# Prompt attention: two sliding-window score items packed side by side in one pair of PSUM banks, with new score waits and emission order

A Trainium2 kernel in raw Bass, reviewed for correctness before it was run.

## The reference

~~~python
import math
import jax, jax.numpy as jnp
from jax import lax
import numpy as np
D_MODEL = 1024
BATCH = 1
SEQ = 1024
DEPTH = 2
DEC_BATCH = 8
DEC_SEQ = 4
PAST_LEN = 4096
PAGE_SIZE = 128
N_MIXERS = 2
HEAD_DIM = 64
A_HEADS = 12
A_KV_HEADS = 4
A_GROUP = A_HEADS // A_KV_HEADS
WINDOW = 128
BLOCK = 128
W_BUF = min(WINDOW, PAST_LEN)
B_WIDTH = 768
B_GROUPS = 4
B_GROUP_DIM = B_WIDTH // B_GROUPS
CHUNK = 128
X_HEADS = 4
X_WIDTH = X_HEADS * HEAD_DIM
N_MEM = 256
D_FF = 2816
CONV_W = 3
N_A = (DEPTH + 1) // 2
N_B = DEPTH // 2
A_Q = A_HEADS * HEAD_DIM
A_KV = A_KV_HEADS * HEAD_DIM
A_IN = A_Q + 2 * A_KV + X_WIDTH
A_OUT = A_Q + X_WIDTH
B_IN = 2 * B_WIDTH + X_WIDTH
B_OUT = B_WIDTH + X_WIDTH
EPS = 1e-6
NEG = -1e30
kernel_name = 'swa_sink_gmlp_chunk_memattn_convffn_step'
def rms_norm(x, g):
    xf = x.astype(jnp.float32)
    y = xf * lax.rsqrt(jnp.mean(xf * xf, axis=-1, keepdims=True) + EPS)
    return (y * g.astype(jnp.float32)).astype(x.dtype)
def alibi_slopes(n):
    def pow2(m):
        start = 2.0 ** (-8.0 / m)
        return [start ** (i + 1) for i in range(m)]
    p = 2 ** int(math.floor(math.log2(n)))
    s = pow2(p)
    if p < n:
        s = s + pow2(2 * p)[0::2][: n - p]
    return jnp.asarray(s, jnp.float32)
def sink_gqa_attention(q, k, v, dist, valid, slopes, sinks):
    *lead, nq, _, hd = q.shape
    qg = q.reshape(*lead, nq, A_KV_HEADS, A_GROUP, hd)
    s = jnp.einsum('...qhgd,...khd->...hgqk', qg, k).astype(jnp.float32) * (hd ** -0.5)
    s = s - slopes.reshape(A_KV_HEADS, A_GROUP, 1, 1) * dist[..., None, None, :, :]
    s = jnp.where(valid[..., None, None, :, :], s, NEG)
    sink = sinks.astype(jnp.float32).reshape(A_KV_HEADS, A_GROUP, 1, 1)
    m = jnp.maximum(jnp.max(s, axis=-1, keepdims=True), sink)
    e = jnp.exp(s - m)
    p = e / (jnp.sum(e, axis=-1, keepdims=True) + jnp.exp(sink - m))
    o = jnp.einsum('...hgqk,...khd->...qhgd', p.astype(v.dtype), v)
    return o.reshape(*lead, nq, A_HEADS * hd)
def swa_prompt(q, k, v, slopes, sinks):
    n, t = q.shape[:2]
    nb = t // BLOCK
    qb = q.reshape(n, nb, BLOCK, A_HEADS, HEAD_DIM)
    def band(x):
        xb = x.reshape(n, nb, BLOCK, A_KV_HEADS, HEAD_DIM)
        prev = jnp.pad(xb[:, :-1], ((0, 0), (1, 0), (0, 0), (0, 0), (0, 0)))
        return jnp.concatenate([prev, xb], axis=2)
    i = jnp.arange(BLOCK)[:, None]
    j = jnp.arange(2 * BLOCK)[None, :]
    d = i + BLOCK - j
    kpos = jnp.arange(nb)[:, None, None] * BLOCK - BLOCK + j[None]
    valid = (d >= 0) & (d < WINDOW) & (kpos >= 0)
    dist = jnp.broadcast_to(d.astype(jnp.float32), valid.shape)
    o = sink_gqa_attention(qb, band(k), band(v), dist[None], valid[None], slopes, sinks)
    return o.reshape(n, t, A_Q)
def swa_sample(q, k_new, v_new, k_buf, v_buf, slopes, sinks):
    s = q.shape[1]
    k = jnp.concatenate([k_buf, k_new], axis=1)
    v = jnp.concatenate([v_buf, v_new], axis=1)
    i = jnp.arange(s)[:, None]
    j = jnp.arange(W_BUF + s)[None, :]
    d = i + W_BUF - j
    valid = (d >= 0) & (d < WINDOW)
    o = sink_gqa_attention(q, k, v, d.astype(jnp.float32)[None], valid[None], slopes, sinks)
    return o, k[:, -W_BUF:], v[:, -W_BUF:]
def chunk_spatial_gate(u, vn, w_s, b_s):
    n, t, _ = vn.shape
    L = min(t, CHUNK)
    vc = vn.reshape(n, t // L, L, B_GROUPS, B_GROUP_DIM)
    w = jnp.tril(w_s[:, :L, :L])
    mixed = jnp.einsum('gij,ncjgd->ncigd', w, vc) + b_s[:, :L].T[None, None, :, :, None]
    return u * mixed.reshape(n, t, B_WIDTH)
def memory_kv(mem, g, w, kg):
    n, m, _ = mem.shape
    kv = rms_norm(mem, g) @ w
    mk, mv = jnp.split(kv, 2, axis=-1)
    mk = rms_norm(mk.reshape(n, m, X_HEADS, HEAD_DIM), kg)
    return mk, mv.reshape(n, m, X_HEADS, HEAD_DIM)
def memory_attention(q, mk, mv):
    n, t = q.shape[:2]
    s = jnp.einsum('nthd,nmhd->nhtm', q, mk).astype(jnp.float32) * (HEAD_DIM ** -0.5)
    p = jax.nn.softmax(s, axis=-1)
    o = jnp.einsum('nhtm,nmhd->nthd', p.astype(mv.dtype), mv)
    return o.reshape(n, t, X_WIDTH)
def conv_ffn(x, g, w_in, conv_w, conv_b, w_down, prefix):
    t = x.shape[1]
    gu = rms_norm(x, g) @ w_in
    a, up = jnp.split(gu, 2, axis=-1)
    full = jnp.concatenate([prefix, a], axis=1)
    c = conv_b + sum(conv_w[r] * full[:, r:r + t] for r in range(CONV_W))
    y = (jax.nn.silu(c) * up) @ w_down
    return y, full[:, -(CONV_W - 1):]
def run_group(x, p, is_prompt, mem=None, mem_k_in=None, mem_v_in=None,
              win_k_in=None, win_v_in=None, conv_in=None):
    n, t, _ = x.shape
    slopes = alibi_slopes(A_HEADS)
    win_k, win_v, chunk_v, mem_ks, mem_vs, convs = [], [], [], [], [], []
    for i in range(DEPTH):
        if is_prompt:
            mk, mv = memory_kv(mem, p['mem_norm_g'][i], p['w_mem_kv'][i], p['xk_norm'][i])
            mem_ks.append(mk)
            mem_vs.append(mv)
        else:
            mk, mv = mem_k_in[i], mem_v_in[i]
        h = rms_norm(x, p['norm1_g'][i])
        if i % N_MIXERS == 0:
            a = i // N_MIXERS
            z = h @ p['w_in_a'][a]
            q, k, v, xq = jnp.split(z, [A_Q, A_Q + A_KV, A_Q + 2 * A_KV], axis=-1)
            q = rms_norm(q.reshape(n, t, A_HEADS, HEAD_DIM), p['q_norm_a'][a])
            k = rms_norm(k.reshape(n, t, A_KV_HEADS, HEAD_DIM), p['k_norm_a'][a])
            v = v.reshape(n, t, A_KV_HEADS, HEAD_DIM)
            if is_prompt:
                o = swa_prompt(q, k, v, slopes, p['sinks_a'][a])
                nk, nv = k[:, t - W_BUF:], v[:, t - W_BUF:]
            else:
                o, nk, nv = swa_sample(q, k, v, win_k_in[a], win_v_in[a], slopes, p['sinks_a'][a])
            win_k.append(nk)
            win_v.append(nv)
            w_out = p['w_out_a'][a]
        else:
            b = i // N_MIXERS
            z = h @ p['w_in_b'][b]
            uv, xq = z[..., :2 * B_WIDTH], z[..., 2 * B_WIDTH:]
            u, v = jnp.split(jax.nn.gelu(uv, approximate=False), 2, axis=-1)
            vn = rms_norm(v, p['v_norm_b'][b])
            o = chunk_spatial_gate(u, vn, p['w_s_b'][b], p['b_s_b'][b])
            chunk_v.append(vn[:, ((t - 1) // CHUNK) * CHUNK:])
            w_out = p['w_out_b'][b]
        xq = rms_norm(xq.reshape(n, t, X_HEADS, HEAD_DIM), p['xq_norm'][i])
        xo = memory_attention(xq, mk, mv)
        x = x + jnp.concatenate([o, xo], axis=-1) @ w_out
        prefix = jnp.zeros((n, CONV_W - 1, D_FF), x.dtype) if is_prompt else conv_in[i]
        yf, cst = conv_ffn(x, p['norm2_g'][i], p['w_ffn_in'][i], p['conv_w'][i],
                           p['conv_b'][i], p['w_down'][i], prefix)
        convs.append(cst)
        x = x + yf
    return (x, jnp.stack(win_k), jnp.stack(win_v), jnp.stack(chunk_v),
            mem_ks, mem_vs, jnp.stack(convs))
def setup_inputs(seed: int = 0) -> dict:
    key = jax.random.key(seed)
    ks = jax.random.split(key, 32)
    f32 = jnp.float32
    res = (2 * DEPTH) ** -0.5
    def nrm(k, shape, scale):
        return jax.random.normal(k, shape, f32) * scale
    def gain(k, shape):
        return 1.0 + 0.02 * jax.random.normal(k, shape, f32)
    return {
        'x_prompt': nrm(ks[0], (BATCH, SEQ, D_MODEL), 1.0),
        'x_sample': nrm(ks[1], (DEC_BATCH, DEC_SEQ, D_MODEL), 1.0),
        'cache_win_k': nrm(ks[2], (N_A, DEC_BATCH, W_BUF, A_KV_HEADS, HEAD_DIM), 1.0),
        'cache_win_v': nrm(ks[3], (N_A, DEC_BATCH, W_BUF, A_KV_HEADS, HEAD_DIM), 1.0),
        'cache_mem_k': nrm(ks[4], (DEPTH, DEC_BATCH, N_MEM, X_HEADS, HEAD_DIM), 1.0),
        'cache_mem_v': nrm(ks[5], (DEPTH, DEC_BATCH, N_MEM, X_HEADS, HEAD_DIM), 1.0),
        'state_conv': nrm(ks[6], (DEPTH, DEC_BATCH, CONV_W - 1, D_FF), 1.0),
        'mem_prompt': nrm(ks[7], (BATCH, N_MEM, D_MODEL), 1.0),
        'norm1_g': gain(ks[8], (DEPTH, D_MODEL)),
        'norm2_g': gain(ks[9], (DEPTH, D_MODEL)),
        'mem_norm_g': gain(ks[10], (DEPTH, D_MODEL)),
        'w_in_a': nrm(ks[11], (N_A, D_MODEL, A_IN), D_MODEL ** -0.5),
        'q_norm_a': gain(ks[12], (N_A, HEAD_DIM)),
        'k_norm_a': gain(ks[13], (N_A, HEAD_DIM)),
        'sinks_a': nrm(ks[14], (N_A, A_HEADS), 0.5),
        'w_out_a': nrm(ks[15], (N_A, A_OUT, D_MODEL), A_OUT ** -0.5 * res),
        'w_in_b': nrm(ks[16], (N_B, D_MODEL, B_IN), D_MODEL ** -0.5),
        'v_norm_b': gain(ks[17], (N_B, B_WIDTH)),
        'w_s_b': nrm(ks[18], (N_B, B_GROUPS, CHUNK, CHUNK), CHUNK ** -0.5),
        'b_s_b': gain(ks[19], (N_B, B_GROUPS, CHUNK)),
        'w_out_b': nrm(ks[20], (N_B, B_OUT, D_MODEL), B_OUT ** -0.5 * res),
        'w_mem_kv': nrm(ks[21], (DEPTH, D_MODEL, 2 * X_WIDTH), D_MODEL ** -0.5),
        'xq_norm': gain(ks[22], (DEPTH, HEAD_DIM)),
        'xk_norm': gain(ks[23], (DEPTH, HEAD_DIM)),
        'w_ffn_in': nrm(ks[24], (DEPTH, D_MODEL, 2 * D_FF), D_MODEL ** -0.5),
        'conv_w': nrm(ks[25], (DEPTH, CONV_W, D_FF), CONV_W ** -0.5),
        'conv_b': nrm(ks[26], (DEPTH, D_FF), 0.02),
        'w_down': nrm(ks[27], (DEPTH, D_FF, D_MODEL), D_FF ** -0.5 * res),
    }
def reference(x_prompt, x_sample, cache_win_k, cache_win_v, cache_mem_k, cache_mem_v,
              state_conv, mem_prompt, norm1_g, norm2_g, mem_norm_g, w_in_a, q_norm_a,
              k_norm_a, sinks_a, w_out_a, w_in_b, v_norm_b, w_s_b, b_s_b, w_out_b,
              w_mem_kv, xq_norm, xk_norm, w_ffn_in, conv_w, conv_b, w_down):
    p = dict(norm1_g=norm1_g, norm2_g=norm2_g, mem_norm_g=mem_norm_g, w_in_a=w_in_a,
             q_norm_a=q_norm_a, k_norm_a=k_norm_a, sinks_a=sinks_a, w_out_a=w_out_a,
             w_in_b=w_in_b, v_norm_b=v_norm_b, w_s_b=w_s_b, b_s_b=b_s_b, w_out_b=w_out_b,
             w_mem_kv=w_mem_kv, xq_norm=xq_norm, xk_norm=xk_norm, w_ffn_in=w_ffn_in,
             conv_w=conv_w, conv_b=conv_b, w_down=w_down)
    (y_prompt, win_k_prompt, win_v_prompt, chunk_v_prompt, mem_ks, mem_vs,
     conv_prompt) = run_group(x_prompt, p, True, mem=mem_prompt)
    mem_k_prompt = jnp.stack(mem_ks)
    mem_v_prompt = jnp.stack(mem_vs)
    (y_sample, win_k_sample, win_v_sample, chunk_v_sample, _, _,
     conv_sample) = run_group(x_sample, p, False, mem_k_in=cache_mem_k, mem_v_in=cache_mem_v,
                              win_k_in=cache_win_k, win_v_in=cache_win_v, conv_in=state_conv)
    return (y_prompt, y_sample, win_k_prompt, win_v_prompt, chunk_v_prompt, mem_k_prompt,
            mem_v_prompt, conv_prompt, win_k_sample, win_v_sample, chunk_v_sample, conv_sample)
_drawn_inputs = setup_inputs
def setup_inputs(seed=0):
    import zlib
    import numpy as np
    out = dict(_drawn_inputs(seed))
    spreads = {}
    factors = {'norm1_g': 2.717,
     'mem_norm_g': 2.832,
     'q_norm_a': 8.0,
     'k_norm_a': 2.791,
     'sinks_a': 18.777,
     'v_norm_b': 8.466,
     'b_s_b': 25.116,
     'xq_norm': 23.095,
     'conv_b': 7.178,
     'norm2_g': 2.689}
    for name, (base, spread) in spreads.items():
        noise = np.random.default_rng([zlib.crc32(name.encode()), seed]).standard_normal(out[name].shape)
        drawn = base * np.exp(spread * noise) if base else spread * noise
        out[name] = __import__('jax').numpy.asarray(drawn.astype(out[name].dtype))
    for name, factor in factors.items():
        out[name] = (out[name] * factor).astype(out[name].dtype)
    return out
~~~

## The kernel before

This version passed the check below.

Parts that the change does not touch are left out, as marked.

~~~python
from contextlib import ExitStack
import concourse.bass as bass
from concourse import mybir
F32 = mybir.dt.float32
F32R = mybir.dt.float32r
ACT = mybir.ActivationFunctionType
ALU = mybir.AluOpType
AX = mybir.AxisListType.X
P = 128
D_MODEL = 1024
KD = D_MODEL // P
SEQ = 1024
DEC_BATCH = 8
DEC_SEQ = 4
TS = DEC_BATCH * DEC_SEQ
T = TS + SEQ
NCH = 3
CH = T // NCH
BLOCK = 128
NB = SEQ // BLOCK
HD = 64
A_KV = 4
N_MEM = 256
D_FF = 2816
NF = D_FF // P
NG = NF // 2
EPS = 1e-6
N_MEMU = 8
IN_A, IN_B, OUT_U = 12, 14, 8
FFN_UNITS = 3 * NF
R_INA = 0
R_OUTA = R_INA + IN_A
R_FFN = [R_OUTA + OUT_U, 0]
R_INB = R_FFN[0] + 2 * NF
R_OUTB = R_INB + IN_B
R_FFN[1] = R_OUTB + OUT_U
S_INA = N_MEMU
S_OUTA = S_INA + IN_A
S_FFN = [S_OUTA + OUT_U, 0]
S_INB = S_FFN[0] + FFN_UNITS
S_OUTB = S_INB + IN_B
S_FFN[1] = S_OUTB + OUT_U
N_STREAM = S_FFN[1] + FFN_UNITS
SEL_ALL = 10
ALL_ROW = 20
NSEL = 11
N_SSQ = (KD - 1) * NCH
RING = 4
KEYS_S = BLOCK + TS
# ... lines 50 to 53 left out
NORM_ORDER = [*range(24, 30), *range(24)]
STAT_AT = {(3, 0): [0], (3, 1): [1], (3, 2): [2], (4, 1): [3], (5, 1): [4], (6, 1): [5], (7, 1): [6], (8, 1): [7],
           (11, 0): [8, 9]}
MEM_AT = {(6, 2): 2, (7, 0): 5, (7, 2): 3, (8, 0): 6}
SETS_AT = {9: [(0, 4), (1, 0), (1, 4), (2, 0), (2, 4), (3, 0)], 10: [(0, 4), (1, 0), (1, 4), (2, 0), (2, 4), (3, 0)],
           11: [(2, 4), (3, 0)]}
def set_at(u, c, k):
    at = SETS_AT.get(u, [])
    return 6 * (u - 9) + at.index((c, k)) if (c, k) in at else None
def piece(e):
    return e // KD, e % KD
FRONT = [("in", 0), ("in", 1)]
for _u in range(2, IN_A):
    FRONT.append(("in", _u))
    if _u < 6:
        FRONT += [("mem", 2 * (_u - 2)), ("mem", 2 * (_u - 2) + 1)]
X_LANDS = [0, 2, 4, 8, 16]
FRONT_RB = [6, 7, 5]
NORM_BANK = [6, 7, 5]
MEANS_AFTER = [1, 2, 9]
def mean_bank(u, c):
    return 6 + c if c < 2 else 3 * ((u + 1) % 2) + 2
FRONT_X = [(0, 0), (1, 0), (0, 1), (1, 1), (0, 2), (1, 2)]
def item_pairs(layer):
    out = [("mem", p, 2 * b) for p in range(2) for b in range(NB // 2)]
    if layer == 0:
        out += [("swa", q, 2 * b) for q in range(6) for b in range(NB // 2)]
    return out
def item(layer, n):
    kind, q, b = item_pairs(layer)[n // 2]
    return kind, q, b + n % 2
def down_bank(q, last):
    return (3 + (q + 1) % 5) if not last else [0, 1, 2, 6, 7][q] if q < 5 else 3 + q % 5
SAMPLE_AT = (8, 0)
PE_STEPS = ({0: ("window scores", 0, 0), 1: ("window scores", 0, 1), 2: ("window scores", 1, 0), 3: ("window scores", 1, 1),
             4: ("window scores", 2, 0), 5: ("window scores", 2, 1), 6: ("memory scores", 0, 0), 7: ("memory scores", 0, 1),
             8: ("memory scores", 1, 0), 9: ("memory scores", 1, 1), 12: ("window turn",), 13: ("new turn",),
             14: ("memory turn",), 15: ("window values", 0), 16: ("window values", 1), 17: ("window values", 2),
             18: ("memory values", 0), 19: ("memory values", 1), 20: ("first outputs",), 22: ("last outputs",)},
            {0: ("all memory scores",), 3: ("memory turn",), 4: ("all memory values",), 5: ("last outputs",)})
ACT_STEPS = ({7: ("window exp", 0), 8: ("window exp", 2), 10: ("memory exp",), 12: ("window turn",), 13: ("new turn",),
              14: ("memory turn",), 16: ("window values",), 19: ("memory values",)},
             {1: ("memory exp",), 3: ("memory turn",), 4: ("memory values",)})
DVE_STEPS = ({1: ("window bias", 0), 2: ("memory queries", 0), 3: ("window bias", 1), 4: ("memory queries", 1),
              5: ("window bias", 2), 6: ("window top",), 9: ("memory top",), 10: ("window sums",), 11: ("memory sums",),
              20: ("outputs", 0), 21: ("outputs", 2), 22: ("outputs", 4), 23: ("outputs", 6)},
             {0: ("memory top",), 2: ("memory sums",), 5: ("outputs", 6)})
POOL_STEPS = ({10: ("window norm",), 11: ("memory norm",)}, {2: ("memory norm",)})
AHEAD = 2
CUT_ORDER = ([6, 7, 0, 1, 2, 3, 4, 5], [0, 1, 2, 3, 4, 5, 6, 7])
def step_of(steps, layer, it):
    return steps[layer].get(it - SAMPLE_AT[layer], (None,))
def mem_tile(layer, p):
    return (8 if layer == 0 else 12) + p
def out_tile(layer, k):
    return k if k < 6 else mem_tile(layer, k - 6)
def hybrid_step(nc, d, o, slopes):
    ctx = ExitStack()
    with ctx:
        cursor = [(nc.sbuf_base + 31) // 32 * 32]
        def size(shape):
            n = 4
            for s in shape[1:]:
                n *= s
            return (n + 31) // 32 * 32
        def put(name, shape, dt=F32):
            t = nc.alloc_sbuf_tensor_at(name, shape, dt, offset=cursor[0])
            cursor[0] += size(shape)
            return t
        def sem(name):
            return ctx.enter_context(nc.semaphore(name))
        x = put("x", [P, KD, T])
        raw = put("raw", [P, 2, D_MODEL])
        w_hi = put("w_hi", [P, 2, D_MODEL], F32R)
        w_lo = put("w_lo", [P, 2, D_MODEL], F32R)
        ident = put("ident", [P, P])
        sel = put("sel", [P, NSEL, 32])
        gain = put("gain", [P, 6, KD])
        hgain = put("hgain", [P, 6])
        qgain = put("qgain", [P, 3])
# ... lines 134 to 208 left out
        s_exp = put("s_exp", [P, RING, 2, 258])
        s_raw = put("s_raw", [P, 2, 2, 258])
        bias = put("bias", [P, 2, 2, 256])
        k_tok = put("k_tok", [TS, 256])
# ... lines 213 to 241 left out
        d_hi = put("d_hi", [P, 2, D_MODEL], F32R)
        d_lo = put("d_lo", [P, 2, D_MODEL], F32R)
        g_hi = put("g_hi", [P, 2, T], F32R)
        g_lo = put("g_lo", [P, 2, T], F32R)
        a_buf = put("a_buf", [P, 2, 48 + 2 + SEQ])
        c_buf = put("c_buf", [P, 2, T])
        g_f = put("g_f", [P, T])
        assert cursor[0] <= keep_at - size([P, NSEL, P])
        top = nc.sbuf_usable_end // 32 * 32
        cursor[0] = top - (2 * size([P, T]) + size([P, 4, CH]) + 2 * size([P, CH]))
        assert cursor[0] >= mix_at, (cursor[0], mix_at)
        ssq = put("ssq", [P, T])
        sq_ring = put("sq_ring", [P, 4, CH])
        assert hole_at >= mix_at + size([P, 2, T]) and hole_end <= cursor[0]
        root = put("root", [96, CH])
        rstd_at = cursor[0]
        rstd = put("rstd", [96, CH])
        after_rstd = cursor[0]
        cursor[0] = rstd_at
        rstd_lo = put("rstd_lo", [96, CH], F32R)
        cursor[0] = after_rstd
        rb_at = cursor[0]
        assert stat_at >= rb_at and hole_end <= rstd_at - size([96, CH])
        rb = put("rb", [P, T])
        assert mix_at + size([P, 2, T]) <= rb_at and gate_at + size([P, 2, T]) <= rb_at
        assert end_a <= top and end_b <= top, (end_a, end_b, top)
        ps = ctx.enter_context(nc.psum_tensor("ps", [P, 8, 512], F32))
        def banks(b, n, width):
            return ps[:, b:b + n, :].rearrange("p b n -> p (b n)")[:, 0:width]
        consts = sem("consts_landed")
        consts2 = sem("sel_t_landed")
        gain_landed = sem("gain_landed")
        x_landed = [sem(f"x_landed{j}") for j in range(len(X_LANDS))]
        mem_landed = sem("mem_landed")
        state_landed = sem("state_landed")
        raw_landed = [sem(f"raw_landed{s}") for s in range(2)]
        hi_cut = sem("hi_cut")
        prepped = sem("units_prepared")
        proj = sem("chunks_projected")
        freed = [sem(f"chunks_taken{s}") for s in range(2)]
        squared = sem("squares_written")
        squared_x = sem("x_squares_written")
        added_x = sem("x_squares_added")
        first_landed, first_hi, first_lo = sem("first_half_landed"), sem("first_half_high"), sem("first_half_low")
        first_scaled = sem("first_units_scaled")
        ssq_added = sem("squares_added")
        ssq_sum = sem("square_sums")
        rooted = sem("roots_written")
        recip = sem("rstd_written")
        ones_made = sem("ones_made")
        sel_cut, z_hi = sem("sel_t_rounded"), sem("z_rstd_high_part")
        spread = sem("rstd_spread")
        rb_taken = sem("rstd_of_tokens_written")
        h_cut = sem("h_high_parts")
        h_ready = sem("h_low_parts")
# ... lines 297 to 301 left out
        mem_sqd, mem_add, mem_st, mem_root, mem_rs = (sem(f"mem_{n}") for n in
            ("squared", "squares_added", "stat", "root", "rstd"))
        mem_hc, mem_hr = (sem(f"mem_h_{n}") for n in ("high", "ready"))
        mem_rbt, mem_stored = sem("mem_rstd_of_tokens_written"), sem("mem_v_stored")
        mem_kn, mem_vt = sem("mem_k_normed"), sem("mem_v_turned")
# ... lines 307 to 313 left out
        for l in range(2):
            names = ("z_sq", "z_stat", "z_root", "z_rstd", "z_spread", "z_normed", "turned", "turned_taken",
                     "caches", "qpad_zeroed", "qpad_filled", "s_scores", "s_biased", "s_max", "s_exped", "s_recip",
                     "s_normed", "s_turned", "s_turned_taken", "ppad_zeroed", "s_pv", "s_o_taken", "s_o_turned", "s_pv_taken",
                     "s_keys", "scored", "bias_made", "sink_put", "ready", "exped", "recip",
                     "normed", "pturned", "pturned_taken", "pv", "o_taken", "o_cut", "o_done", "gate_in", "masked",
                     "gate_turned", "gate_taken", "gate_mixed", "gate_biased", "gate_mult", "gelud", "z_sq_added")
# ... lines 321 to 329 left out
        CONST_LOADS = [("ident", ident), ("sel", sel), ("hgain", hgain), ("vgain", vgain),
                       ("cols", cols), ("sink_p", sink_p), ("sink_s", sink_s), ("conv_c", conv_c),
                       ("nd_p", nd_p), ("nd_s", nd_s)]
        NCONST = len(CONST_LOADS)
# ... lines 334 to 392 left out
        def _(pool):
# ... lines 394 to 400 left out
            def add_squares(w, parts):
                for p in parts:
# ... lines 403 to 407 left out
                    pool.tensor_tensor(ch, ch, sq_ring[:, p % 4], ALU.add).then_inc(ssq_added, 1)
            def low_pairs(n0, pairs):
                with pool.Fori(0, pairs) as i:
                    for s in range(2):
                        low_up(2 * i + n0 + s, s, s)
# ... lines 413 to 447 left out
            for l in range(2):
# ... lines 449 to 459 left out
                def normalise(n):
                    kind, q, b = item(l, n)
                    w0 = BLOCK if kind == "swa" and b == 0 else 0
                    pool.wait_ge(m["recip"], n + 1)
                    for half in range(2):
                        v = se[:, n % RING, half, w0:256]
                        ins = pool.tensor_scalar(v, v, st[:, n % 4, 2, half:half + 1], 1.0, ALU.mult, ALU.mult)
                    ins.then_inc(m["normed"], 1)
# ... lines 468 to 480 left out
                for it, (kind, q, b) in enumerate(item_pairs(l)):
# ... lines 482 to 485 left out
                    if l == 0 and it == 1:
# ... lines 487 to 490 left out
                        pool.memset(sp_pad[:, :, :], 0.0).then_inc(m["ppad_zeroed"], 1)
                    if kind == "swa" and b == 0 and 1 <= q < 5:
                        pool.wait_ge(m["ready"], 2 * it)
                        make_bias(q + 1)
                    sample_step(*step_of(POOL_STEPS, l, it))
# ... lines 496 to 514 left out
        def _(pe):
# ... lines 516 to 570 left out
            def mem_unit(n, r, u):
                l, bank = r // 4, 3 * ((u + 1) % 2) + r % 2
                pe.wait_ge(prepped, n + 1)
                if r % 2 == 0:
                    pe.wait_ge(freed[(u + 1) % 2], 3 * ((u + 1) // 2))
                landed = (lambda k: pe.wait_ge(mem_hr, KD * l + k + 1)) if r % 4 == 0 else None
                products(ps[:, bank, 0:N_MEM], lambda k: w_hi[:, n % 2, k * P:(k + 1) * P],
                         lambda k: w_lo[:, n % 2, k * P:(k + 1) * P], lambda k: hm_hi[:, k, :],
                         lambda k: hm_lo[:, k, :], range(KD), landed=landed).then_inc(mem_proj, 1)
# ... lines 580 to 658 left out
            def sample_step(l, step, a=0, b=0):
                m = mx[l]
                def in_groups(out, stationary, moving, first, last, skip=False, halves=(0, 1)):
# ... lines 662 to 666 left out
                    return mm
                if step == "window scores":
                    if a == 0 and b == 0:
                        pe.wait_ge(m["turned_taken"], 6)
# ... lines 671 to 679 left out
                def memory_scores(i, par):
                    return in_groups(ps[:, 7, 0:N_MEM], q_pad[:, 0, i, :], lambda e: s_mk[l][:, i, e, :], i == 0, i == 1,
                                     halves=(par,))
                if step == "memory scores":
                    if a == 0 and b == 0:
                        pe.wait_ge(m["qpad_filled"], 2)
                        pe.wait_ge(m["s_biased"], 3)
                    mm = memory_scores(a, b)
                    if a == 1 and b == 1:
                        mm.then_inc(m["s_scores"], 1)
                if step == "all memory scores":
                    pe.wait_ge(m["qpad_filled"], 1)
                    pe.wait_ge(m["caches"], 16 * 2)
# ... lines 693 to 707 left out
                if step == "memory turn":
# ... lines 709 to 715 left out
                    mm.then_inc(m["s_turned"], 1)
                def window_values(j, at):
                    out = ps[:, 7, at:at + 256]
                    pe.matmul(out, sp_new[:, j, :], v_tok[0:TS, NB, :], start=True, stop=False, skip_group_check=True)
                    return in_groups(out, sp_pad[:, j, :], lambda b: s_v[:, b, :], False, True, skip=True)
# ... lines 721 to 779 left out
                        if q >= 2:
                            pe.wait_ge(m["gate_biased"], q - 1)
                        if q == 0:
                            pe.wait_ge(freed[1], 3 * ((R_INB + IN_B) // 2))
                        if q == NB:
                            first_scores()
                        out = banks(4 - 2 * (q % 2), 2, 768)
                        ww = ws4 if kind == "s" else ws_t
                        for t in range(6):
                            for half in range(2):
                                grp = (2 * t + half) // 3
                                f0 = t * P + 64 * half
                                if (2 * t) // 3 == (2 * t + 1) // 3:
                                    if half == 0:
                                        mm = pe.matmul(out[:, t * P:t * P + w], vn_tok[0:w, q % 2, f0:f0 + P],
                                                       ww[:, grp, :], start=True, stop=True)
                                else:
                                    mm = pe.matmul(out[64 * half:64 * half + 64, t * P:t * P + w],
                                                   vn_tok[0:w, q % 2, f0:f0 + 64], ww[:, grp, :], start=True, stop=True)
                        mm.then_inc(m["gate_mixed"], 1)
            def prompt_attention(l):
                m = mx[l]
                pairs = item_pairs(l)
                se, pt = (s_exp, p_t) if l == 0 else (s_exp1, p_t1)
                M = len(pairs)
                def scores(n):
                    kind, q, b = item(l, n)
                    if n >= 2:
                        pe.wait_ge(m["ready"] if item(l, n - 2)[0] == "swa" else m["exped"], n - 1)
                    q0 = TS + b * BLOCK
                    for part in range(2):
                        for half in range(2):
                            rows, lanes = slice(64 * half, 64 * half + 64), slice(64 * part, 64 * part + 64)
                            out = ps[lanes, 2 * (n % 2) + half]
                            if kind == "swa":
                                w0, w1 = max(BLOCK if b == 0 else 0, 64 * part), 192 + 64 * part
                                keys = z[rows, 6 + q // 3, q0 - BLOCK + w0:q0 - BLOCK + w1]
                            else:
                                w0, w1 = 0, 256
                                keys = mem_k[rows, 2 * l + q, :]
                            tile = q if kind == "swa" else mem_tile(l, q)
                            mm = pe.matmul(out[:, w0:w1], z[rows, tile, q0 + 64 * part:q0 + 64 * part + 64], keys,
                                           start=True, stop=True)
                    mm.then_inc(m["scored"], 1)
                def first_outputs():
                    pe.wait_ge(prepped, (S_OUTA, S_OUTB)[l] + 1)
                    pe.wait_ge(m["exped"], 2 * M)
                    pe.wait_ge(freed[0], 3 * ((R_OUTA, R_OUTB)[l] // 2))
                    chunk(0, 0, 0, CUT_ORDER[l][0:AHEAD],
                          lambda k: pe.wait_ge(m["o_done"], CUT_ORDER[l].index(k) + 1), last=False)
                def turn(n):
                    kind, q, b = item(l, n)
                    pe.wait_ge(m["normed"], n + 1)
                    if n == 0 and l == 0:
                        pe.wait_ge(m["turned_taken"], 2)
                    if n == 0 and l == 1:
                        pe.wait_ge(m["gate_biased"], NB + 1)
                    if n >= 2 and n % 2 == 0:
                        pe.wait_ge(m["pturned_taken"], n)
                    for kc in range(1 if kind == "swa" and b == 0 else 0, 2):
                        for half in range(2):
                            at = (n % 2) * 256 + (kc * 2 + half) * 64
                            for part in range(2):
                                rows = slice(64 * part, 64 * part + 64)
                                mm = pe.transpose(ps[:, 4 + part, at:at + 64],
                                                  se[rows, n % RING, half, kc * P:(kc + 1) * P], ident[rows, rows])
                    mm.then_inc(m["pturned"], 1)
                def values(n):
                    kind, q, b = item(l, n)
                    pe.wait_ge(m["pturned_taken"], n + 1)
                    if n % 2 == 0 and n >= 2:
                        pe.wait_ge(m["o_taken"], n // 2)
                    kc0 = 1 if kind == "swa" and b == 0 else 0
                    for kc in range(kc0, 2):
                        for half in range(2):
                            if kind == "swa":
                                g = 2 * (q // 3) + half
                                vals = v_tok[:, b - 1 + kc, g * HD:(g + 1) * HD]
                            else:
                                vals = mem_v[:, l, kc, (2 * q + half) * HD:(2 * q + half + 1) * HD]
                            at = (kc * 2 + half) * P
                            o0 = (n % 2) * P
                            mm = pe.matmul(ps[64 * half:64 * half + 64, 6, o0:o0 + P], vals, pt[:, n % 2, at:at + P],
                                           start=(kc == kc0), stop=(kc == 1))
                    if n % 2 == 1:
                        mm.then_inc(m["pv"], 1)
                def turn_values(q):
                    bank = 4 + q if q < 2 else 7
                    if q >= 2:
                        pe.wait_ge(m["turned_taken"], q + 2)
                    for b in (2 * q, 2 * q + 1):
                        for t in range(2):
                            at = ((b % 2) * 2 + t) * P
                            mm = pe.transpose(ps[:, bank, at:at + P], z[:, 10 + t, TS + b * BLOCK:TS + (b + 1) * BLOCK],
                                              ident[:, :])
                    mm.then_inc(m["turned"], 1)
# ... lines 876 to 879 left out
                    for t in range(2):
                        mm = pe.transpose(ps[0:TS, 7, (2 + t) * P:(3 + t) * P], z[:, 10 + t, 0:TS], ident[:, :])
                    mm.then_inc(m["turned"], 1)
                if l == 0:
                    pe.wait_ge(mem_vd, 2)
                    pe.wait_ge(freed[0], 3 * ((R_INA + IN_A) // 2))
                    pe.wait_ge(freed[1], 3 * ((R_INA + IN_A) // 2))
                    scores(0)
                    scores(1)
                    z_set(14)
                    turn_values(0)
                    turn_values(1)
                    scores(2)
                    scores(3)
                if l == 1:
                    gate(lambda: scores(0))
                    pe.wait_ge(m["gate_biased"], NB)
                for it in range(0 if l == 1 else 2, M + 2):
                    if l == 0 and it == 2:
                        turn(0)
                        turn(1)
                    turns_first = 3 <= it < 10 or (l == 1 and it == 2)
                    if turns_first:
                        turn(2 * (it - 2))
                        turn(2 * (it - 2) + 1)
                    if it < M and (l == 0 or it > 0):
                        scores(2 * it)
                    if it >= 2 and (l == 1 or it > 2) and not turns_first:
                        turn(2 * (it - 2))
                        turn(2 * (it - 2) + 1)
                    if it == M + 1:
                        first_outputs()
                    if it < M:
                        scores(2 * it + 1)
                    if l == 0:
                        sample_step(l, *step_of(PE_STEPS, l, it))
                    if it >= 2:
                        values(2 * (it - 2))
                        values(2 * (it - 2) + 1)
                    if l == 0 and it == 2:
                        turn_sample_rows()
                    if l == 0 and it in (3, 4):
                        turn_values(it - 1)
                    if l == 1:
                        sample_step(l, *step_of(PE_STEPS, l, it))
            for l in range(2):
                m = mx[l]
                s0, r0, nu = (S_INA, R_INA, IN_A) if l == 0 else (S_INB, R_INB, IN_B)
                tiles = stat_tiles(l)
                if l == 0:
                    warm_up()
                    front()
                    for n, (kind, q) in enumerate(FRONT):
                        if n >= 2 and kind == "in":
                            def after(c):
                                if q == 2 and c == 0:
                                    x_square_sums()
                                if q == 2 and c == 1:
                                    front_spreads()
                                if q == 2 and c == 2:
# ... lines 940 to 1032 left out
        def _(act):
# ... lines 1034 to 1152 left out
            def sample_step(l, step, a=0):
                m = mx[l]
                ss = s_stat if l == 0 else s_stat1
                def spread_batches(at, n, src):
                    dst = sp_pad[:, at:at + n, :].rearrange("p j (c u r) -> p (j c) u r", c=4, u=4)
                    scopy(dst[:, :, 0:4:3, :], src.rearrange("p (q b r) -> p q b r", b=2, r=16)) \
                        .then_inc(m["s_turned_taken"], 1)
# ... lines 1160 to 1191 left out
            def prompt_attention(l):
                m = mx[l]
                se, pt, st = (s_exp, p_t, stat) if l == 0 else (s_exp1, p_t1, stat1)
                M = len(item_pairs(l))
                def exps(n):
                    kind, q, b = item(l, n)
                    act.wait_ge(m["ready"], n + 1)
                    if l == 1 and n == 0:
                        act.wait_ge(m["gate_mixed"], NB)
                    if l == 1 and n in (1, 2):
                        act.wait_ge(m["gate_mult"], NB + n - 1)
                    if n >= RING:
                        act.wait_ge(m["pturned"], n - RING + 1)
                    w0 = BLOCK if kind == "swa" and b == 0 else 0
                    for half in range(2):
                        if kind == "swa":
                            dst, src, sign = se[:, n % RING, half, w0:257], s_raw[:, n % 2, half, w0:257], -1.0
                        else:
                            dst, src, sign = se[:, n % RING, half, 0:256], ps[:, 2 * (n % 2) + half, 0:256], 1.0
                        ins = act.activation(dst, src, ACT.Exp, bias=st[:, n % 4, 0, half:half + 1], scale=sign,
                                             accum_out=st[:, n % 4, 1, half:half + 1])
                    ins.then_inc(m["exped"], 1)
                def take(n):
                    kind, q, b = item(l, n)
                    b0 = 2 if kind == "swa" and b == 0 else 0
                    if n == 16 and l == 0:
                        act.wait_ge(v_stored, 16)
                    if n % 2 == 0:
                        act.wait_ge(m["pturned"], n + 2)
                    if n >= 2:
                        act.wait_ge(m["pv"], n // 2)
                    at = (n % 2) * 256
                    scopy(pt[:, n % 2, b0 * P:4 * P].rearrange("p (b r k) -> p r b k", r=2, k=64),
                          ps[:, 4:6, at + 64 * b0:at + 256].rearrange("p r (b k) -> p r b k", k=64)) \
                        .then_inc(m["pturned_taken"], 1)
                def cut(e):
# ... lines 1228 to 1359 left out
            for l in range(2):
# ... lines 1361 to 1367 left out
                for n, (kind, u) in enumerate(FRONT if l == 0 else [("in", v) for v in range(IN_B)]):
# ... lines 1369 to 1378 left out
                    if l == 1 and u >= 1:
                        high_up(S_INB + u + 2, r + 2)
                    if kind == "mem":
                        mem_part(n, u)
                        if n == 4:
# ... lines 1384 to 1473 left out
        def _(dve):
            TT, TSC, STT = dve.tensor_tensor, dve.tensor_scalar, dve.scalar_tensor_tensor
# ... lines 1476 to 1571 left out
            def fill(l, pad, tile, both=(0, 1)):
                m = mx[l]
                qv = q_pad[:, pad].rearrange("p i (c u r) -> p i c u r", c=4, u=4)
                for i in both:
                    for half in range(2):
                        rows = slice(64 * half, 64 * half + 64)
                        at = (2 * i + half) * DEC_SEQ
                        ins = dve.tensor_copy(qv[rows, i, :, 0:4:3, at:at + DEC_SEQ],
                                              z[rows, tile(i), 0:TS].rearrange("p (c b t) -> p c b t", c=4, b=2))
                return ins
            def sample_step(l, step, a=0):
# ... lines 1583 to 1613 left out
                if step == "outputs":
                    dve.wait_ge(m["s_o_turned"], 1 if l == 1 or a < 4 else 2)
                    out = ps[:, 7, :].rearrange("p (t b r) -> p t b r", t=4, b=DEC_BATCH)
                    for t in (a, a + 1):
                        i = t // 3 if t < 6 else t - 6
                        for half in range(2):
                            rows = slice(64 * half, 64 * half + 64)
                            at = (2 * i + half) * DEC_SEQ
                            ins = dve.tensor_copy(z[rows, out_tile(l, t), 0:TS].rearrange("p (b t) -> p b t", b=DEC_BATCH),
                                                  out[rows, t % 4, :, at:at + DEC_SEQ])
                    if a in (2, 6):
                        ins.then_inc(m["s_pv_taken"], 1)
# ... lines 1626 to 1642 left out
            def prompt_attention(l):
                m = mx[l]
                pairs = item_pairs(l)
                st = stat if l == 0 else stat1
                M = len(pairs)
# ... lines 1648 to 1650 left out
                            ins = dve.tensor_copy(s_k[:, i, :, BLOCK:KEYS_S],
                                                  z[:, 6 + i, 0:TS][:, None, :].to_broadcast([P, DEC_BATCH, TS]))
                        ins.then_inc(m["s_keys"], 1)
                        dve.wait_ge(m["qpad_zeroed"], 1)
                    ins = fill(0, j, lambda i: 3 * i + j)
                    if j == 2:
                        ins.then_inc(m["qpad_filled"], 1)
                def top(n):
                    kind, q, b = item(l, n)
                    s4 = n % 4
                    if n >= 4:
                        dve.wait_ge(m["normed"], n - 3)
                    if kind == "swa":
                        i, j = q // 3, q % 3
                        if n >= 2:
                            dve.wait_ge(m["exped"], n - 1)
                        if b < 2:
                            dve.tensor_copy(s_raw[:, n % 2, :, 256:257],
                                            nsink_p[:, 6 * i + j:6 * i + j + 4:3].rearrange("p (h o) -> p h o", o=1)) \
                                .then_inc(m["sink_put"], 1)
                        if b == 0:
                            dve.wait_ge(m["bias_made"], 2 * q + 2)
                        dve.wait_ge(m["scored"], n + 1)
                        w0 = BLOCK if b == 0 else 0
                        for half in range(2):
                            head = 6 * i + 3 * half + j
                            ins = dve.tensor_tensor_reduce(
                                out=s_raw[:, n % 2, half, w0:256], in0=ps[:, 2 * (n % 2) + half, w0:256],
                                in1=bias[:, q % 2, half, w0:256], scale=-1.0, scalar=nsink_p[:, head:head + 1],
                                op0=ALU.add, op1=ALU.min, accum_out=st[:, s4, 0, half:half + 1])
                        if b < 2:
                            dve.wait_ge(m["sink_put"], 2 * q + b + 1)
                        ins.then_inc(m["ready"], 1)
                    else:
                        dve.wait_ge(m["scored"], n + 1)
                        src = ps[:, 2 * (n % 2):2 * (n % 2) + 2, 0:256]
                        dve.tensor_reduce(st[:, s4, 0, :], src, AX, ALU.max, negate=True).then_inc(m["ready"], 1)
                def scale(n):
                    dve.wait_ge(m["exped"], n + 1)
                    dve.reciprocal(st[:, n % 4, 2, :], st[:, n % 4, 1, :]).then_inc(m["recip"], 1)
                def out(p):
                    kind, q, b = pairs[p]
                    t0 = TS + b * BLOCK
                    dve.wait_ge(m["pv"], p + 1)
                    dve.tensor_copy(z[:, q if kind == "swa" else mem_tile(l, q), t0:t0 + 2 * BLOCK],
                                    ps[:, 6, 0:2 * BLOCK]).then_inc(m["o_taken"], 1)
                def low(e):
                    c, k = e // KD, CUT_ORDER[l][e % KD]
                    cs = slice(c * CH, (c + 1) * CH)
                    dve.wait_ge(m["o_cut"], e + 1)
                    TT(h_lo[:, k, cs], z[:, out_tile(l, k), cs], h_hi[:, k, cs].bitcast(F32), ALU.subtract) \
                        .then_inc(m["o_done"], 1)
                def gate():
                    def bias(q, w):
                        mv = mixed[:, (q + 1) % 2, :].rearrange("p (t n) -> p t n", t=6)[:, :, 0:w]
# ... lines 1706 to 1759 left out
            def ffn(l):
# ... lines 1761 to 1798 left out
                def take(f, r, s, wide):
                    ab = a_buf[:, s]
                    for c in range(NCH):
# ... lines 1802 to 1808 left out
                        else:
                            at = 50 + c * CH - TS
                            ins = TT(ab[:, at:at + CH], ps[:, c, 0:CH], rb[:, c * CH:(c + 1) * CH], ALU.mult)
                        ins.then_inc(freed[0], 1)
                def scale(f, s):
# ... lines 1814 to 1866 left out
            for l in range(2):
# ... lines 1868 to 1878 left out
                for n, (kind, u) in enumerate(FRONT if l == 0 else [("in", v) for v in range(IN_B)]):
                    if kind == "mem":
                        take_mem(u)
                        if n == 4:
# ... lines 1883 to 1963 left out
def kernel(**inputs):
# ... lines 1965 to 2021 left out
    sel_t = np.tile(sel.transpose(2, 1, 0), (3, 1, 1))
    NEG = -1e32
# ... lines 2024 to 2036 left out
    grp = (2 * np.arange(6)[None] + np.arange(P)[:, None] // 64) // 3
    pairs = lambda v: v.reshape(v.shape[:-2] + (2, P))
    arrays = {
        "w": w,
# ... lines 2041 to 2047 left out
        "nd_p": nd_p, "nd_s": nd_s,
        "s_k": pairs(a["cache_win_k"][0]).transpose(3, 2, 0, 1),
        "s_v": a["cache_win_v"][0].reshape(DEC_BATCH, BLOCK, 256).transpose(1, 0, 2),
        "s_mk": pairs(a["cache_mem_k"]).transpose(0, 4, 3, 1, 2),
        "s_mv": a["cache_mem_v"].reshape(2, DEC_BATCH, 2, P, 256).transpose(0, 3, 2, 1, 4),
        "ws_t": ws.transpose(2, 0, 1), "ws4": ws4,
        "bb": bs[grp], "bb4": np.tile(bs[grp][:, :, :4], (1, 1, DEC_BATCH)),
# ... lines 2055 to 2061 left out
    d = {k: nc.dram_tensor(f"in_{k}", v.shape, fp, kind="ExternalInput").ap() for k, v in arrays.items()}
# ... lines 2063 to 2067 left out
    o = {k: nc.dram_tensor(f"out_{k}", s, fp, kind="ExternalOutput").ap() for k, s in out_shapes.items()}
# ... lines 2069 to 2074 left out
    win = lambda v: v.reshape(1, -1, BLOCK, A_KV, HD)
    mem = lambda v: np.stack([rows(v[:, 2 * l:2 * l + 2]) for l in range(2)]).reshape(2, 1, N_MEM, 4, HD)
    state = g["state"].transpose(0, 3, 2, 1).reshape(2, 18, D_FF)
    outs = (
        y[TS:].reshape(1, SEQ, D_MODEL), y[:TS].reshape(DEC_BATCH, DEC_SEQ, D_MODEL),
        win(rows(g["win_k_p"])), win(rows(g["win_v_p"])),
        rows(g["chunk_p"]).reshape(1, 1, BLOCK, 768),
        mem(g["mem_k"]), mem(g["mem_v"]),
        state[:, 16:].reshape(2, 1, 2, D_FF),
        win(g["win_k_s"]), win(g["win_v_s"]),
# ... lines 2085 to 2089 left out
~~~

## The change

The change lets TensorE run further ahead in the sliding-window part of prompt attention. A window item needs only 256 of a bank's 512 columns, so both items of a pair go into the left and right halves of one bank pair, and successive pairs alternate between banks 0–1 and 2–3. `scores` then waits once per window pair, on the consumer of the bank pair's previous use, and both items of a window pair are issued back to back. Memory items keep their old placement and waits.

~~~diff
--- before.py
+++ after.py
@@ -102,8 +102,10 @@
 AHEAD = 2
 CUT_ORDER = ([6, 7, 0, 1, 2, 3, 4, 5], [0, 1, 2, 3, 4, 5, 6, 7])
 def step_of(steps, layer, it):
     return steps[layer].get(it - SAMPLE_AT[layer], (None,))
+def score_at(kind, n):
+    return (2 * (n % 2), 0) if kind == "mem" else (2 * (n // 2 % 2), 256 * (n % 2))
 def mem_tile(layer, p):
     return (8 if layer == 0 else 12) + p
 def out_tile(layer, k):
     return k if k < 6 else mem_tile(layer, k - 6)
@@ -265,8 +267,11 @@
         rb = put("rb", [P, T])
         assert mix_at + size([P, 2, T]) <= rb_at and gate_at + size([P, 2, T]) <= rb_at
         assert end_a <= top and end_b <= top, (end_a, end_b, top)
         ps = ctx.enter_context(nc.psum_tensor("ps", [P, 8, 512], F32))
+        def score_out(kind, n, half):
+            bank, at = score_at(kind, n)
+            return ps[:, bank + half, at:at + 256]
         def banks(b, n, width):
             return ps[:, b:b + n, :].rearrange("p b n -> p (b n)")[:, 0:width]
         consts = sem("consts_landed")
         consts2 = sem("sel_t_landed")
@@ -803,15 +808,20 @@
                 se, pt = (s_exp, p_t) if l == 0 else (s_exp1, p_t1)
                 M = len(pairs)
                 def scores(n):
                     kind, q, b = item(l, n)
-                    if n >= 2:
-                        pe.wait_ge(m["ready"] if item(l, n - 2)[0] == "swa" else m["exped"], n - 1)
+                    if kind == "mem" and n >= 2:
+                        pe.wait_ge(m["exped"], n - 1)
+                    if kind == "swa" and n % 2 == 0:
+                        if item(l, n - 4)[0] == "mem":
+                            pe.wait_ge(m["exped"], n - 1 if n == 16 else n - 2)
+                        else:
+                            pe.wait_ge(m["ready"], n - 2)
                     q0 = TS + b * BLOCK
                     for part in range(2):
                         for half in range(2):
                             rows, lanes = slice(64 * half, 64 * half + 64), slice(64 * part, 64 * part + 64)
-                            out = ps[lanes, 2 * (n % 2) + half]
+                            out = score_out(kind, n, half)[lanes]
                             if kind == "swa":
                                 w0, w1 = max(BLOCK if b == 0 else 0, 64 * part), 192 + 64 * part
                                 keys = z[rows, 6 + q // 3, q0 - BLOCK + w0:q0 - BLOCK + w1]
                             else:
@@ -903,14 +913,16 @@
                         turn(2 * (it - 2))
                         turn(2 * (it - 2) + 1)
                     if it < M and (l == 0 or it > 0):
                         scores(2 * it)
+                    if it < M and pairs[it][0] == "swa":
+                        scores(2 * it + 1)
                     if it >= 2 and (l == 1 or it > 2) and not turns_first:
                         turn(2 * (it - 2))
                         turn(2 * (it - 2) + 1)
                     if it == M + 1:
                         first_outputs()
-                    if it < M:
+                    if it < M and pairs[it][0] == "mem":
                         scores(2 * it + 1)
                     if l == 0:
                         sample_step(l, *step_of(PE_STEPS, l, it))
                     if it >= 2:
@@ -1674,9 +1686,9 @@
                         w0 = BLOCK if b == 0 else 0
                         for half in range(2):
                             head = 6 * i + 3 * half + j
                             ins = dve.tensor_tensor_reduce(
-                                out=s_raw[:, n % 2, half, w0:256], in0=ps[:, 2 * (n % 2) + half, w0:256],
+                                out=s_raw[:, n % 2, half, w0:256], in0=score_out(kind, n, half)[:, w0:256],
                                 in1=bias[:, q % 2, half, w0:256], scale=-1.0, scalar=nsink_p[:, head:head + 1],
                                 op0=ALU.add, op1=ALU.min, accum_out=st[:, s4, 0, half:half + 1])
                         if b < 2:
                             dve.wait_ge(m["sink_put"], 2 * q + b + 1)
~~~

## The check

The check is the build for the chip, then a run in the instruction-level simulator with its race detector on. The run must end, and the outputs must be finite and agree with the reference within bounds. The ways it can end:

A. it passes
B. a data race: two accesses to the same memory (SBUF, PSUM or DRAM) that nothing orders, a PSUM bank conflict among them
C. a semaphore race: a wait that different increments can meet, or an increment or clear that is not ordered with a wait and can change what the wait sees
D. deadlock or hang: instructions wait on each other for ever, whether the build finds the cycle, the simulator stops, or the run times out
E. NaN or inf turns up in an output or on the way
F. wrong values: finite, but they differ from the reference by more than the check allows
G. a read of memory that was never written or still holds another tile's data, or an access out of bounds
H. the build refuses the kernel: no space, an operand or instruction that the hardware rules do not allow, or a check of the builder such as low-precision accumulation
I. the chip stops the program with an error

## The review, before the run

**Bank placement.** Layer 0 has 8 memory pairs (items 0–15) and 24 window pairs (items 16–63). `score_at` puts items 16 and 17 in banks 0–1 at columns 0:256 and 256:512. Items 18 and 19 go to banks 2–3, and items 20 and 21 return to banks 0–1. Layer 1 has only memory items and keeps its addresses.

**Reuse of a bank pair (safe).**
- Item 16 waits `exped` ≥ 15, which covers item 14, the last reader of banks 0–1.
- Item 18 waits `exped` ≥ 16, which covers item 15 in banks 2–3.
- Item 20 waits `ready` ≥ 18, so tops 16 and 17 are done. Later pairs follow the same arithmetic.

**Inside one pair (least trusted).** The last matmul of `scores(16)` raises `scored` to 17. `scores(17)` follows at once, and its only wait sits behind `n % 2 == 0`, so item 17 has none. It writes columns 256:512 of banks 0 and 1 on all four quadrants.

The reader was not changed to match. `top(16)` still runs `dve.wait_ge(m["scored"], n + 1)`, that is `scored` ≥ 17, and then reads banks 0 and 1 through `score_out(kind, n, half)[:, w0:256]`. Nothing orders this VectorE read against item 17's TensorE writes to the same banks and quadrants.

The columns are disjoint, but the Trainium skill's PSUM page says two engines on one bank and quadrant collide even at disjoint columns. The old code was safe because item n+1 lay in the other bank pair.

The overlap is also likely in time. At item 16 the PE's wait on `exped` ≥ 15 means VectorE has already finished `top(14)`. It can therefore start `top(16)` while the four matmuls of `scores(17)` are running. The pattern returns in all 24 window pairs.

Neighbouring code guards this case. `take` waits `pturned` ≥ n+2 on even n, and `values` raises `pv` only on odd n. `top` would need `scored` ≥ n+2 on an even window item.

**Unwritten columns (second suspicion).** Window scores are trimmed: `w0, w1 = max(BLOCK if b == 0 else 0, 64 * part), 192 + 64 * part`. An odd item therefore leaves two corners unwritten:
- lanes 0–63 at local columns 192:256, now bank columns 448:512;
- lanes 64–127 at local columns 0:64, now bank columns 256:320.

`top` reads all 256 columns and relies on the −1e32 mask over stale finite data. Previously, memory scores had filled columns 0:256. Visible earlier writers of banks 0–3 reach column 352 (`CH`) at most. Columns 448:512 are probably never written before `top(17)`, unless hidden warm-up or turning code covers them. NaN plus a finite mask remains NaN. This read follows `top(16)`, so the bank conflict comes earlier.

**Deadlock (none found).** The PE waits are looser than before for odd items. At trip `it`, `scores(2*it)` needs tops up to 2·it−3. Those depend on exps up to 2·it−5, and so on turns up to 2·it−9, which earlier trips issued.

**Counts.** `scored` and `ready` still rise once per item, in order, each from one engine. The `exped` thresholds match.

**Other buffers.** The `s_raw` parity wait (`exped` ≥ n−1), the four `stat` slots (`normed` ≥ n−3) and the bias ring are unchanged. `first_outputs` still waits for `exped` ≥ 2M before it takes its bank.

**Written bits.** Each score matmul is a complete `start=True, stop=True` group. Clearing the bank's bits leaves item 16's data intact. Each bank always takes its score writes from the same half, so row tiles do not meet.

**Shapes.** Column 256 + 256 ends exactly at 512, and each matmul stays within one bank. The memory path's literal addresses agree with `score_at`.

Chances: A 0.11, B 0.63, C 0.01, D 0.02, E 0.10, F 0.02, G 0.10, H 0.005, I 0.005.

Forecast: B.

## The result

The version read memory that it had not written, or went out of bounds.

~~~text
RuntimeError: Attempt to read data for psum tensor ps (id: 1) accessed memory that's partially uninitialized
~~~

## The repair

A later version passed the same check. Against the failing version:

~~~diff
--- before.py
+++ after.py
@@ -97,20 +97,18 @@
 DVE_STEPS = ({1: ("window bias", 0), 2: ("memory queries", 0), 3: ("window bias", 1), 4: ("memory queries", 1),
               5: ("window bias", 2), 6: ("window top",), 9: ("memory top",), 10: ("window sums",), 11: ("memory sums",),
               20: ("outputs", 0), 21: ("outputs", 2), 22: ("outputs", 4), 23: ("outputs", 6)},
              {0: ("memory top",), 2: ("memory sums",), 5: ("outputs", 6)})
 POOL_STEPS = ({10: ("window norm",), 11: ("memory norm",)}, {2: ("memory norm",)})
 AHEAD = 2
 CUT_ORDER = ([6, 7, 0, 1, 2, 3, 4, 5], [0, 1, 2, 3, 4, 5, 6, 7])
 def step_of(steps, layer, it):
     return steps[layer].get(it - SAMPLE_AT[layer], (None,))
-def score_at(kind, n):
-    return (2 * (n % 2), 0) if kind == "mem" else (2 * (n // 2 % 2), 256 * (n % 2))
 def mem_tile(layer, p):
     return (8 if layer == 0 else 12) + p
 def out_tile(layer, k):
     return k if k < 6 else mem_tile(layer, k - 6)
 def hybrid_step(nc, d, o, slopes):
     ctx = ExitStack()
     with ctx:
         cursor = [(nc.sbuf_base + 31) // 32 * 32]
         def size(shape):
@@ -262,21 +260,18 @@
         cursor[0] = rstd_at
         rstd_lo = put("rstd_lo", [96, CH], F32R)
         cursor[0] = after_rstd
         rb_at = cursor[0]
         assert stat_at >= rb_at and hole_end <= rstd_at - size([96, CH])
         rb = put("rb", [P, T])
         assert mix_at + size([P, 2, T]) <= rb_at and gate_at + size([P, 2, T]) <= rb_at
         assert end_a <= top and end_b <= top, (end_a, end_b, top)
         ps = ctx.enter_context(nc.psum_tensor("ps", [P, 8, 512], F32))
-        def score_out(kind, n, half):
-            bank, at = score_at(kind, n)
-            return ps[:, bank + half, at:at + 256]
         def banks(b, n, width):
             return ps[:, b:b + n, :].rearrange("p b n -> p (b n)")[:, 0:width]
         consts = sem("consts_landed")
         consts2 = sem("sel_t_landed")
         gain_landed = sem("gain_landed")
         x_landed = [sem(f"x_landed{j}") for j in range(len(X_LANDS))]
         mem_landed = sem("mem_landed")
         state_landed = sem("state_landed")
         raw_landed = [sem(f"raw_landed{s}") for s in range(2)]
@@ -803,30 +798,25 @@
                                                    vn_tok[0:w, q % 2, f0:f0 + 64], ww[:, grp, :], start=True, stop=True)
                         mm.then_inc(m["gate_mixed"], 1)
             def prompt_attention(l):
                 m = mx[l]
                 pairs = item_pairs(l)
                 se, pt = (s_exp, p_t) if l == 0 else (s_exp1, p_t1)
                 M = len(pairs)
                 def scores(n):
                     kind, q, b = item(l, n)
-                    if kind == "mem" and n >= 2:
-                        pe.wait_ge(m["exped"], n - 1)
-                    if kind == "swa" and n % 2 == 0:
-                        if item(l, n - 4)[0] == "mem":
-                            pe.wait_ge(m["exped"], n - 1 if n == 16 else n - 2)
-                        else:
-                            pe.wait_ge(m["ready"], n - 2)
+                    if n >= 2:
+                        pe.wait_ge(m["ready"] if item(l, n - 2)[0] == "swa" else m["exped"], n - 1)
                     q0 = TS + b * BLOCK
                     for part in range(2):
                         for half in range(2):
                             rows, lanes = slice(64 * half, 64 * half + 64), slice(64 * part, 64 * part + 64)
-                            out = score_out(kind, n, half)[lanes]
+                            out = ps[lanes, 2 * (n % 2) + half]
                             if kind == "swa":
                                 w0, w1 = max(BLOCK if b == 0 else 0, 64 * part), 192 + 64 * part
                                 keys = z[rows, 6 + q // 3, q0 - BLOCK + w0:q0 - BLOCK + w1]
                             else:
                                 w0, w1 = 0, 256
                                 keys = mem_k[rows, 2 * l + q, :]
                             tile = q if kind == "swa" else mem_tile(l, q)
                             mm = pe.matmul(out[:, w0:w1], z[rows, tile, q0 + 64 * part:q0 + 64 * part + 64], keys,
                                            start=True, stop=True)
@@ -1681,19 +1671,19 @@
                                             nsink_p[:, 6 * i + j:6 * i + j + 4:3].rearrange("p (h o) -> p h o", o=1)) \
                                 .then_inc(m["sink_put"], 1)
                         if b == 0:
                             dve.wait_ge(m["bias_made"], 2 * q + 2)
                         dve.wait_ge(m["scored"], n + 1)
                         w0 = BLOCK if b == 0 else 0
                         for half in range(2):
                             head = 6 * i + 3 * half + j
                             ins = dve.tensor_tensor_reduce(
-                                out=s_raw[:, n % 2, half, w0:256], in0=score_out(kind, n, half)[:, w0:256],
+                                out=s_raw[:, n % 2, half, w0:256], in0=ps[:, 2 * (n % 2) + half, w0:256],
                                 in1=bias[:, q % 2, half, w0:256], scale=-1.0, scalar=nsink_p[:, head:head + 1],
                                 op0=ALU.add, op1=ALU.min, accum_out=st[:, s4, 0, half:half + 1])
                         if b < 2:
                             dve.wait_ge(m["sink_put"], 2 * q + b + 1)
                         ins.then_inc(m["ready"], 1)
                     else:
                         dve.wait_ge(m["scored"], n + 1)
                         src = ps[:, 2 * (n % 2):2 * (n % 2) + 2, 0:256]
                         dve.tensor_reduce(st[:, s4, 0, :], src, AX, ALU.max, negate=True).then_inc(m["ready"], 1)
~~~

## Which parts matter

Each of these was run through the same check:

- only the part of the repair at lines 812 to 818 (from `if kind == "mem" and n >= 2:`) of the failing version: read memory that it had not written, or went out of bounds, as before
- only the part of the repair at lines 823 to 823 (from `out = score_out(kind, n, half)[lanes]`) of the failing version: read memory that it had not written, or went out of bounds, as before
- only the part of the repair at lines 1690 to 1690 (from `out=s_raw[:, n % 2, half, w0:256], in0=score_out(kind, n, half)[:, w0:`) of the failing version: failed with a data race ("PsumBankConflict: PSUM bank conflict (core 0): DVE READ(ps) and the earlier PE WRITE(ps) both use PSUM bank 0, partitions 0-31, and nothing orders them: the earlier instruction is PE instruction #1427 and engine DVE is only synchronized with PE instructions through #1426. Two engines may not access one 2048-byte PSUM bank within the same 32-partition quadrant at the same time, reads included and whether or not their bytes overlap (here partitions 0-63 on PE and 0-127 on DVE): the bank is one single-ported RAM per partition and the hardware does not arbit")
- the repair without its part at lines 106 to 107 (from `def score_at(kind, n):`) of the failing version: passed the check
- the repair without its part at lines 812 to 818 (from `if kind == "mem" and n >= 2:`) of the failing version: failed with a data race ("PsumBankConflict: PSUM bank conflict (core 0): PE WRITE(ps) and the earlier DVE READ(ps) both use PSUM bank 2, partitions 0-31, and nothing orders them: the earlier instruction is DVE instruction #204 and engine PE is only synchronized with DVE instructions through #203. Two engines may not access one 2048-byte PSUM bank within the same 32-partition quadrant at the same time, reads included and whether or not their bytes overlap (here partitions 0-127 on DVE and 0-63 on PE): the bank is one single-ported RAM per partition and the hardware does not arbitr")

## Why

**The fault.** The reader's address moved to columns where the trimmed writes leave corners, at least one of which no visible earlier write had filled. Three lines make it:

- `score_at` returns `(2 * (n // 2 % 2), 256 * (n % 2))` for window items, so every odd window item lies at bank columns 256:512.
- `scores` still trims each write: `w0, w1 = max(BLOCK if b == 0 else 0, 64 * part), 192 + 64 * part`.
- `top` reads the whole width on every item with b above 0: `in0=score_out(kind, n, half)[:, w0:256]`.

**The arithmetic.** Layer 0 has 8 memory pairs, items 0–15. Item 16 is the window item q=0, b=0, and item 17 is q=0, b=1. For item 17, part 0 (lanes 0–63) writes local columns 0:192, which are bank columns 256:448. Part 1 (lanes 64–127) writes local columns 64:256, which are 320:512.

`top(17)` has `w0 = 0`, so it reads 256:512 on all 128 lanes. Two corners lack a window write: lanes 0–63 at 448:512 and lanes 64–127 at 256:320. The visible earlier writers of these banks reach column 352 (`CH` = 1056/3) or 256 (memory scores). Unless code left out filled it, that leaves 448:512 on lanes 0–63 unwritten, which fits "partially uninitialized".

The trim was equally wide before the change. It was harmless there because memory scores had filled columns 0:256 of banks 0–3. The corners then held finite numbers at positions outside the window: row i admits only j from i+1 to i+128.

**What the runs decide.**

- Restoring only the read address (line 1690) removes the message. That run stops on another fault, so it points to this operand without proving it alone.
- Restoring only the write address (line 823) leaves the failure, since odd items are then read from columns their scores never touch.
- Restoring only the waits (lines 812 to 818) leaves it, since they move no address.

**A second fault.** The line-1690 run then stops on a bank conflict: a DVE read and a PE write in bank 0, with DVE synchronised only up to the instruction just before that write. This fits `top(16)`, which waits `scored` ≥ 17, against the first matmul of `scores(17)`. That matmul writes bank 0, lanes 0–63, and has no wait because of `n % 2 == 0`. The message names no item. Item 16's read address and wait are the same in the failing version, so by the code the conflict was there too, unreported.

**The repair.** Lines 823 and 1690 together return write and read to columns 0:256 of alternating bank pairs. This removes the read of unwritten bytes and the sharing of a bank within a pair. It cures these two, though it still relies on earlier writes, the memory scores among them, having filled the trimmed corners.

The waits at 812 to 818 belong to the repair for another reason. Once odd items use banks 2–3 again, an odd item without a wait can overwrite a bank still being read. The repair without that part fails with such a conflict in bank 2.

Removing `score_at` is only clean-up, as the run that keeps it passes. The new emission order (`if it < M and pairs[it][0] == "swa":`) stays in the repaired version, which passes, so it does not fail by itself.

**Not settled.** The message gives no bank, column or instruction. `top(17)` is the first candidate by count, but the tool does not name it. Nothing shown explains why this error was reported ahead of the bank conflict. Keeping the packing while filling the right halves beforehand and making `top` wait for both items was not run.

## On a chip

The stale read alone might be harmless: by the Trainium skill's PSUM page a bank keeps what earlier work left, or reads 0.0 in a fresh process, and a finite value much smaller than the mask at an out-of-window position should vanish under the large negative mask, while a leftover NaN or a huge value could spread. The mask's construction is in lines left out, so this part is inference. The bank conflict in the same code could do real harm wherever the two accesses overlap in time, since that page reports an error status and mostly wrong data for colliding reads.

## The review in hindsight

The review found the cause but chose another letter. Its second suspicion named the two corners, bank columns 448:512 and 256:320, the limit of 352, and `top(17)` as the reader.

The step that went wrong is "This read follows `top(16)`, so the bank conflict comes earlier." It assumed that the tool reports faults in the order of the VectorE instructions. No line of the code says so, and the result shows the uninitialised read reported first.

The corner deserved more than G at 0.10. The trim in `scores`, the full-width read in `top`, and the limits `CH` = 352 and `N_MEM` = 256 made it a firm finding as far as the visible code goes.

The bank conflict itself was real. The run that restores only line 1690 reports a DVE read against a PE write in bank 0, as the review described.

## What to carry to other kernels

When a buffer region moves, check not only what is written there but what the old place had been given by earlier, unrelated writes. A reader wider than its writer may have depended on that leftover data, and a mask added afterwards does not make unwritten bytes legal to read. When two items are packed into one PSUM bank, check also that something orders the reader of the first against the writer of the second, since disjoint columns do not separate two engines. Two faults found in one change do not tell which of them a tool will report first.
